# A change to a kernel

A Trainium2 kernel in Tile for eight cores. Each change is traced through the code before it is run; then its result is given, and at the end why.

## The inputs

From the reference program:

~~~python
D_MODEL = 1024
BATCH = 1
SEQ = 512
DEPTH = 1
HEAD_DIM = 64
MIX_WIDTH = D_MODEL
FOX_WIDTH = MIX_WIDTH // 2
SB_WIDTH = MIX_WIDTH - FOX_WIDTH
N_FOX_HEADS = FOX_WIDTH // HEAD_DIM
N_SB_HEADS = SB_WIDTH // HEAD_DIM
IN_PROJ_WIDTH = 3 * FOX_WIDTH + 3 * SB_WIDTH + N_FOX_HEADS
Q_BLOCK = 128
N_MEM = 256
N_XATTN_HEADS = 4
XATTN_HEAD_DIM = D_MODEL // N_XATTN_HEADS
N_GROUPS = 4
EXPERTS_PER_GROUP = 4
N_EXPERTS = N_GROUPS * EXPERTS_PER_GROUP
TOP_K_IN_GROUP = 2
D_FF_EXPERT = D_MODEL // 4
EPS = 1e-6
kernel_name = "hymba_fox_stickbreak_hmoe_layer"
_drawn_inputs = setup_float32
def setup_float32(seed: int = 0) -> dict:
    key = jax.random.key(0)
    ks = jax.random.split(key, 24)
    f32 = jnp.float32
    nrm = lambda k, shape, scale: jax.random.normal(k, shape, f32) * scale
    gain = lambda k, shape: 1.0 + 0.02 * jax.random.normal(k, shape, f32)
    L = DEPTH
    return {
        "x": jax.random.normal(ks[0], (BATCH, SEQ, D_MODEL), f32),
        "mem": jax.random.normal(ks[1], (BATCH, N_MEM, D_MODEL), f32),
        "norm_mix": gain(ks[2], (L, D_MODEL)),
        "w_in": nrm(ks[3], (L, D_MODEL, IN_PROJ_WIDTH), D_MODEL ** -0.5),
        "b_forget": 3.0 + 0.5 * jax.random.normal(ks[4], (L, N_FOX_HEADS), f32),
        "norm_fox_out": gain(ks[5], (L, FOX_WIDTH)),
        "norm_sb_out": gain(ks[6], (L, SB_WIDTH)),
        "w_out": nrm(ks[7], (L, MIX_WIDTH, D_MODEL), MIX_WIDTH ** -0.5),
        "norm_xattn": gain(ks[8], (L, D_MODEL)),
        "norm_mem": gain(ks[9], (L, D_MODEL)),
        "w_xq": nrm(ks[10], (L, D_MODEL, D_MODEL), D_MODEL ** -0.5),
        "w_xkv": nrm(ks[11], (L, D_MODEL, 2 * D_MODEL), D_MODEL ** -0.5),
        "w_xo": nrm(ks[12], (L, D_MODEL, D_MODEL), D_MODEL ** -0.5),
        "norm_ffn": gain(ks[13], (L, D_MODEL)),
        "w_router_group": nrm(ks[14], (L, D_MODEL, N_GROUPS), D_MODEL ** -0.5),
        "b_router_group": nrm(ks[15], (L, N_GROUPS), 0.01),
        "w_router_expert": nrm(ks[16], (L, D_MODEL, N_EXPERTS), D_MODEL ** -0.5),
        "b_router_expert": nrm(ks[17], (L, N_EXPERTS), 0.01),
        "w_exp_gate": nrm(ks[18], (L, N_EXPERTS, D_MODEL, D_FF_EXPERT), D_MODEL ** -0.5),
        "w_exp_up": nrm(ks[19], (L, N_EXPERTS, D_MODEL, D_FF_EXPERT), D_MODEL ** -0.5),
        "w_exp_down": nrm(ks[20], (L, N_EXPERTS, D_FF_EXPERT, D_MODEL), D_FF_EXPERT ** -0.5),
        "norm_final": gain(ks[21], (D_MODEL,)),
    }
def setup_float32(seed=0):
    import zlib
    import numpy as np
    out = dict(_drawn_inputs(seed))
    spreads = {}
    factors = {'norm_fox_out': 3.122,
     'norm_sb_out': 3.081,
     'norm_xattn': 8.0,
     'norm_mem': 8.0,
     'norm_ffn': 2.87,
     'b_router_group': 64.0,
     'b_router_expert': 6.866,
     'norm_final': 7.56}
    for name, (base, spread) in spreads.items():
        noise = np.random.default_rng([zlib.crc32(name.encode()), seed]).standard_normal(out[name].shape)
        drawn = base * np.exp(spread * noise) if base else spread * noise
        out[name] = __import__('jax').numpy.asarray(drawn.astype(out[name].dtype))
    for name, factor in factors.items():
        out[name] = (out[name] * factor).astype(out[name].dtype)
    return out
def setup_inputs():
    return {k: jnp.asarray(v).astype(jnp.bfloat16) for k, v in setup_float32(0).items()}
~~~

## The kernel

This version passes the check below.

~~~python
import contextlib
import numpy as np
import ml_dtypes
import concourse.bass as bass
import concourse.tile as tile
from concourse import mybir
BF = mybir.dt.bfloat16
H16 = mybir.dt.float16
F32 = mybir.dt.float32
FR = mybir.dt.float32r
ACT = mybir.ActivationFunctionType
ALU = mybir.AluOpType
AX = mybir.AxisListType
GROUPS = [list(range(8))]
ALL8 = ("core_a", "core_b", "hbm")
PAIRS = ("core_b", "hbm", "core_a")
EPS = 1e-6
NEG = -1e30
def input_shard_spec():
    return {
        "mem": (None, ALL8, None),
        "b_forget": (None, ALL8),
        "w_xo": (None, ("core_a", "core_b"), "hbm"),
        "w_exp_gate": (None, PAIRS, None, None),
        "w_exp_up": (None, PAIRS, None, None),
        "w_exp_down": (None, PAIRS, None, None),
    }
def _tables():
    i = np.arange(128)
    r, c = i[:, None], i[None, :]
    ident = (r == c).astype(np.float32)
    mask_qk = np.where(c > r, NEG, 0.0)
    mask_kq = np.where(r > c, NEG, 0.0)
    mask_sb = np.where(r >= c, NEG, 0.0)
    ones = np.ones((128, 128))
    blk = (r // 64 == c // 64).astype(np.float32)
    tb = np.concatenate([mask_qk, mask_kq, mask_sb, ones, blk], axis=1)
    e0 = np.zeros((128, 128))
    e0[:, 0] = i == 0
    ntri = np.where(r >= c, -1.0, 0.0)
    row0 = np.where(r == 0, 1.0, 0.0) * np.ones((128, 128))
    tf = np.concatenate([e0, ntri, -ones, ones, row0], axis=1)
    bf = ml_dtypes.bfloat16
    upto = (r <= c)[:64, :64].astype(np.float32)
    slot = np.ones((64, 1)) * (1 + np.arange(64))[None, :]
    ts = np.concatenate([upto, slot], axis=1)
    fold = (r // 2 == c // 2).astype(np.float32)
    return ident.astype(bf), ident.astype(np.float32), tb.astype(bf), tf.astype(np.float32), ts.astype(bf), fold
def kernel(tc, ins, outs):
    nc = tc.nc
    out = outs[0]
    V, S, T, P, Y = nc.vector, nc.scalar, nc.tensor, nc.gpsimd, nc.sync
    idb_d, idf_d, tb_d, tf_d, ts_d, fold_d = (nc.inline_tensor(a, name=n) for a, n in zip(
        _tables(), ("idb_const", "idf_const", "tb_const", "tf_const", "ts_const", "fold_const")))
    ET = mybir.EngineType
    es = contextlib.ExitStack()
    with es:
        cp_ = es.enter_context(tc.sbuf_pool(name="const", bufs=1))
        wp = es.enter_context(tc.sbuf_pool(name="work", bufs=1))
        ps = es.enter_context(tc.psum_pool(name="ps", bufs=8))
        def sb(shape, dt, name, tag=None):
            return wp.tile(shape, dt, name=name, tag=tag or name)
        def cb_(shape, dt, name):
            return cp_.tile(shape, dt, name=name)
        def bank(name, shape=None, dt=F32):
            return ps.tile(shape or [128, 512], dt, name=name, tag="bank")
        @contextlib.contextmanager
        def collective(shared_outs, sems):
            with tc.collective(replica_groups=GROUPS, shared_outs=shared_outs, sems=sems) as cc:
                def send(dst, src, sem, repeat=None, rearrange=None):
                    if repeat:
                        inc = cc.remote_dma_broadcast_einops(dst, src, remote_sem=cc.sems[sem], repeat=repeat)
                    else:
                        inc = cc.remote_dma_broadcast_einops(dst, src, remote_sem=cc.sems[sem], rearrange=rearrange)
                    return lambda: cc.wait_inc(cc.sems[sem], inc, acquire=[dst])
                yield cc, send
        def mm(o, l, r, start, stop=True):
            T.matmul(o, lhsT=l, rhs=r, start=start, stop=stop, skip_group_check=True)
        epst = cb_([128, 1], F32, "epst")
        V.memset(epst[:], EPS)
        def rstd(dst, src, n, name):
            t = sb(list(dst.shape), F32, f"rstd_{name}")
            S.activation(t[:], src, ACT.Ln, scale=1.0 / n, bias=epst[0:dst.shape[0], :])
            S.activation(dst, t[:], ACT.Exp, scale=-0.5)
        LNEXP = "natural_log_exp_and_others"
        es.enter_context(tc.manual_schedule(engines={ET.PE, ET.Activation, ET.DVE, ET.SP}))
        mraw = cb_([32, 1024], BF, "mraw")
        Y.dma_start(out=mraw[:], in_=ins["mem"][0])
        xraw = sb([128, 4, 1024], BF, "xraw")
        for i in range(4):
            Y.dma_start(out=xraw[:, i, :], in_=ins["x"][0, i * 128:(i + 1) * 128, :])
        idb = cb_([128, 128], BF, "idb")
        S.dma_start(out=idb[:], in_=idb_d[:, :])
        ident = idb[:]
        gst0 = cb_([16, 128], BF, "gst0")
        for i, n in enumerate(["norm_mix", "norm_mem"]):
            S.dma_start(out=gst0[i * 8:(i + 1) * 8, :], in_=ins[n][0].rearrange("(k p) -> k p", p=128))
        idf = cb_([128, 128], F32, "idf")
        P.dma_start(out=idf[:], in_=idf_d[:, :])
        identF = idf[:]
        identR = idf[:].bitcast(FR)
        S.preload_act_table_set(LNEXP)
        pid = Y.partition_id()
        w_in = ins["w_in"][0].rearrange("(k p) n -> p k n", p=128)
        wraw = sb([128, 8, 385], BF, "wraw")
        for j, base in enumerate((512, 2048, 0, 1536)):
            Y.dma_start(out=wraw[:, :, j * 64:(j + 1) * 64], in_=w_in[:, :, bass.ds(pid * 64 + base, 64)])
        Y.dma_start(out=wraw[:, :, 384:385], in_=w_in[:, :, bass.ds(pid + 3072, 1)], allow_slow_non_contiguous=True)
        tb = cb_([128, 640], BF, "tb")
        Y.dma_start(out=tb[:], in_=tb_d[:, :])
        mask_qk, mask_kq, mask_sb, ones, blk = (tb[:, i * 128:(i + 1) * 128] for i in range(5))
        for j, base in enumerate((1024, 2560)):
            Y.dma_start(out=wraw[:, :, 256 + j * 64:320 + j * 64], in_=w_in[:, :, bass.ds(pid * 64 + base, 64)])
        w_xkv = ins["w_xkv"][0].rearrange("(k p) n -> p k n", p=128)
        wkv = cb_([128, 8, 384], BF, "wkv")
        Y.dma_start(out=wkv[:, :, 0:128], in_=w_xkv[:, :, bass.ds(pid * 128, 128)])
        tf = cb_([128, 640], F32, "tf")
        Y.dma_start(out=tf[:], in_=tf_d[:, :])
        e0F = tf[:, 0:128]
        ntri, nones, onesR, row0 = (tf[:, i * 128:(i + 1) * 128].bitcast(FR) for i in range(1, 5))
        xown = cb_([64, 1024], BF, "xown")
        Y.dma_start(out=xown[:], in_=ins["x"][0, bass.ds(pid * 64, 64), :])
        Y.dma_start(out=wkv[:, :, 128:384], in_=w_xkv[:, :, bass.ds((pid // 2) * 256 + 1024, 256)])
        wxo = cb_([128, 2, 512], BF, "wxo")
        Y.dma_start(out=wxo[:], in_=ins["w_xo"][0].rearrange("(k p) n -> p k n", p=128))
        wout = cb_([128, 8, 1024], BF, "wout")
        Y.dma_start(out=wout[0:64, :, :], in_=ins["w_out"][0, 0:512, :].rearrange("(k p) n -> p k n", p=64))
        Y.dma_start(out=wout[64:128, :, :], in_=ins["w_out"][0, 512:1024, :].rearrange("(k p) n -> p k n", p=64))
        gstage = cb_([32, 128], BF, "gstage")
        for i, n in enumerate(["norm_xattn", "norm_ffn"]):
            P.dma_start(out=gstage[i * 8:(i + 1) * 8, :], in_=ins[n][0].rearrange("(k p) -> k p", p=128))
        P.dma_start(out=gstage[16:24, :], in_=ins["norm_final"].rearrange("(k p) -> k p", p=128))
        P.dma_start(out=gstage[24:32, 0:64], in_=ins["norm_fox_out"][0].rearrange("(k p) -> k p", p=64))
        P.dma_start(out=gstage[24:32, 64:128], in_=ins["norm_sb_out"][0].rearrange("(k p) -> k p", p=64))
        bfr = cb_([1, 1], BF, "bfr")
        P.dma_start(out=bfr[:], in_=ins["b_forget"][:, :])
        crow = sb([1, 512], F32, "crow")
        zrow = sb([1, 512], F32, "zrow")
        va = sb([128, 4, 128], F32, "va")
        vb = sb([128, 4, 128], F32, "vb")
        junk = sb([128, 1024], BF, "junk")
        junk2 = sb([128, 1024], BF, "junk2")
        msq = sb([32, 1024], BF, "msq")
        ssx = sb([128, 4], F32, "ssx")
        ssm = sb([32, 1], F32, "ssm")
        rsm = sb([32, 1], F32, "rsm")
        ms = sb([32, 1024], F32, "ms")
        qxz = sb([128, 8, 128], H16, "qxz")
        wz = cb_([128, 512], BF, "wz")
        V.memset(wz[:], 0.0)
        crr32 = sb([128, 512], F32, "crr")
        V.memset(crr32[:], 0.0)
        kk32 = sb([128, 512], F32, "kk")
        kb32 = sb([128, 512], F32, "kb")
        V.memset(kk32[64:128, :], 0.0)
        V.memset(kb32[0:64, :], 0.0)
        kk, kb_ = kk32[:].bitcast(FR), kb32[:].bitcast(FR)
        V.memset(zrow[:], 0.0)
        V.tensor_tensor_reduce(msq[:], mraw[:], mraw[:], 1.0, 0.0, ALU.mult, ALU.add, ssm[:])
        def keep_warm(n):
            warm = bank("warm")
            for _ in range(n):
                mm(warm[:], wz[:, 0:128], wz[:], True)
        keep_warm(9)
        g0p = bank("g0p", [128, 16], BF)
        T.transpose(g0p[:], gst0[:], ident[0:16, 0:16])
        g_mm = cb_([128, 16], F32, "g_mm")
        V.memset(va[:], 1.0)
        V.memset(vb[:], 0.0)
        V.tensor_copy(g_mm[:], g0p[:])
        g_mix, g_mem = g_mm[:, 0:8], g_mm[:, 8:16]
        S.activation(junk[:], xraw[:, 0, :], ACT.Square, accum_out=ssx[:, 0:1])
        S.activation(junk[:], xraw[:, 1, :], ACT.Square, accum_out=ssx[:, 1:2])
        rstd(rsm[:], ssm[:], 1024, "m")
        S.activation(junk[:], xraw[:, 3, :], ACT.Square, accum_out=ssx[:, 3:4])
        uT = sb([128, 8, 512], FR, "uT", "big16")
        tps = [bank(f"tp{b}", [128, 2, 512], BF) for b in range(4)]
        def x_transposes(i):
            for k in range(8):
                T.transpose(tps[k // 2][:, k % 2, i * 128:(i + 1) * 128], xraw[:, i, k * 128:(k + 1) * 128], ident)
        x_transposes(0)
        x_transposes(1)
        x_transposes(2)
        x_transposes(3)
        keep_warm(3)
        V.tensor_tensor_reduce(junk2[:], xraw[:, 2, :], xraw[:, 2, :], 1.0, 0.0, ALU.mult, ALU.add, ssx[:, 2:3])
        V.tensor_scalar(ms[:], mraw[:], rsm[:], None, op0=ALU.mult)
        mtp = bank("mtp", [128, 8, 32])
        for k in range(8):
            T.transpose(mtp[:, k, :], ms[:, k * 128:(k + 1) * 128], identF[0:32, 0:32])
        rsx = sb([128, 4], F32, "rsx")
        rsxh = sb([128, 2, 4], BF, "rsxh")
        def evict(k):
            S.activation(uT[:, k, :], tps[k // 2][:, k % 2, :], ACT.Copy, scale=g_mix[:, k:k + 1])
            V.tensor_scalar(uT[:, 4 + k, :], tps[2 + k // 2][:, k % 2, :], g_mix[:, 4 + k:5 + k], None, op0=ALU.mult)
        evict(0)
        rstd(rsx[:], ssx[:], 1024, "x")
        evict(1)
        V.tensor_copy(rsxh[:, 0], rsx[:])
        V.tensor_tensor(rsxh[:, 1], rsx[:], rsxh[:, 0], op=ALU.subtract)
        evict(2)
        evict(3)
        m32 = sb([128, 8, 32], F32, "m32")
        V.tensor_tensor(m32[:], mtp[:], g_mem.unsqueeze(2).to_broadcast([128, 8, 32]), op=ALU.mult)
        wf = sb([128, 8, 385], FR, "wf", "w12")
        for j in range(4):
            P.tensor_copy(wf[:, :, j * 64:(j + 1) * 64], wraw[:, :, j * 64:(j + 1) * 64])
        P.tensor_copy(wf[:, :, 384:385], wraw[:, :, 384:385])
        P.tensor_copy(wf[:, :, 256:384], wraw[:, :, 256:384])
        mhl = sb([128, 8, 2, 32], H16, "mhl")
        P.tensor_copy(mhl[:, :, 0, :], m32[:])
        P.tensor_tensor(mhl[:, :, 1, :], m32[:], mhl[:, :, 0, :], op=ALU.subtract)
        mnT = sb([128, 8, 8, 2, 32], H16, "mnT", "t8a")
        mnTv = mnT[:].rearrange("p r k h t -> p r (k h t)")
        with collective([mnTv], 1) as (cc, send):
            send(mnTv, mhl[:].rearrange("p k h t -> p (k h t)"), 0, repeat="R p f -> S p R f")()
        KO = (0, 4, 1, 5, 2, 6, 3, 7)
        def proj(p, c0, c1, n0=0, n1=8):
            for n_ in range(n0, n1):
                k = KO[n_]
                mm(p, wf[:, k, c0:c1], uT[:, k, :], n_ == 0, n_ == 7)
        qq = sb([128, 512], FR, "qq")
        vT = sb([128, 512], FR, "vT")
        frow = sb([1, 512], F32, "frow")
        pk, pq = bank("pk"), bank("pq")
        rsp = bank("rsp")
        proj(pk[:], 0, 128, 0, 4)
        for t in range(2):
            for i in range(4):
                mm(rsp[:, i * 128:(i + 1) * 128], rsxh[:, t, i:i + 1].to_broadcast([128, 128]), ident, t == 0 and i == 0)
        proj(pk[:], 0, 128, 4, 8)
        proj(pq[:], 128, 256)
        rsb = sb([128, 512], F32, "rsb")
        S.copy(rsb[:], rsp[:])
        S.preload_act_table(ACT.Softplus)
        V.scalar_tensor_tensor(kb_[64:128, :], pk[64:128, :], 0.125, rsb[64:128, :], ALU.mult, ALU.mult)
        V.scalar_tensor_tensor(kk[0:64, :], pk[0:64, :], 0.125, rsb[0:64, :], ALU.mult, ALU.mult)
        bneg = sb([1, 1], F32, "bneg")
        V.tensor_scalar(bneg[:], bfr[:], -1.0, None, op0=ALU.mult)
        V.tensor_tensor(qq[:], pq[:], rsb[:], op=ALU.mult)
        pf_ = bank("pf_", [1, 512])
        proj(pf_[:], 384, 385)
        z0, z1, z2 = bank("z0"), bank("z1"), bank("z2")
        zt = [z0[:, 0:512], z1[:, 0:384], z2[:, 0:256], z1[:, 384:512]]
        spz = sb([128, 1280], FR, "spz")
        off = [0, 512, 896, 1152]
        spv = [spz[:, off[i]:off[i] + 512 - 128 * i] for i in range(4)]
        for kb in (0, 1, 3, 2):
            mm(zt[kb], kb_[:, kb * 128:(kb + 1) * 128], qq[:, kb * 128:512], kb != 3)
            mm(zt[kb][:, 0:128], ident, mask_sb, False)
        V.tensor_tensor(frow[:], pf_[:], rsb[0:1, :], op=ALU.mult)
        S.activation(spv[0], zt[0], ACT.Softplus)
        S.activation(frow[:], frow[:], ACT.Softplus, scale=-1.0, bias=bneg[:])
        V.tensor_tensor_scan(crow[:], frow[:], zrow[:], 0.0, ALU.add, ALU.add)
        crr = crr32[:].bitcast(FR)
        V.tensor_copy(crr[0:1, :], crow[:])
        for kb in (3, 1, 2):
            S.activation(spv[kb], zt[kb], ACT.Softplus)
        S.preload_act_table_set(LNEXP)
        s1a, s1b, s1c = bank("s1a"), bank("s1b"), bank("s1c")
        s1 = [s1b[:, 384:512], s1c[:, 0:256], s1b[:, 0:384], s1a[:, 0:512]]
        SO = (3, 1, 2, 0)
        for i in SO:
            n = (i + 1) * 128
            mm(s1[i], qq[:, i * 128:n], kk[:, 0:n], i != 0)
        for i in SO:
            mm(s1[i][:, i * 128:(i + 1) * 128], ident, mask_qk, False)
        Kf = sb([128, 8, 2, 256], H16, "Kf", "xraw")
        og = sb([128, 8, 64], F32, "og")
        VWf = sb([128, 8, 2, 512], H16, "VWf", "big16")
        Kfv = Kf[:].rearrange("p r h f -> p r (h f)")
        VWfv = VWf[:].rearrange("p r h f -> p r (h f)")
        col_b = collective([Kfv, og[:], VWfv], 3)
        cc, send = col_b.__enter__()
        pv = bank("pv")
        proj(pv[:], 256, 384, 0, 4)
        cps = bank("cps", [128, 4])
        for i in range(4):
            T.transpose(cps[:, i:i + 1], crow[:, i * 128:(i + 1) * 128], identF[0:1, 0:1])
        cc_ = sb([128, 4], F32, "cc_")
        V.tensor_copy(cc_[:], cps[:])
        mx = sb([128, 4], F32, "mx")
        nm = sb([128, 4], BF, "nm")
        for i in SO:
            n = (i + 1) * 128
            mm(s1[i], row0, crr[:, 0:n], False)
        for i in SO:
            V.tensor_reduce(mx[:, i:i + 1], s1[i], axis=AX.X, op=ALU.max)
        V.tensor_scalar(nm[:], mx[:], -1.0, None, op0=ALU.mult)
        proj(pv[:], 256, 384, 4, 8)
        V.tensor_tensor(vT[:], pv[:], rsb[:], op=ALU.mult)
        wxq = sb([128, 8, 1024], BF, "wxq")
        def load_wxq(k0, k1):
            Y.dma_start(out=wxq[:, k0:k1], in_=ins["w_xq"][0, k0 * 128:k1 * 128].rearrange("(k p) n -> p k n", p=128))
        V.tensor_copy(wxq[0:1, 0, 0:1], vT[0:1, 0:1])
        for k0 in (0, 2):
            load_wxq(k0, k0 + 2)
        pz = sb([128, 1280], FR, "pz")
        pzv = [pz[:, off[i]:off[i] + 512 - 128 * i] for i in range(4)]
        for kbs in ((3, 1), (2,), (0,)):
            for kb in kbs:
                mm(zt[kb], ntri, spv[kb], False)
                for k2 in range(kb + 1, 4):
                    mm(zt[kb][:, (k2 - kb) * 128:], nones, spv[k2], False)
            for kb in kbs:
                S.activation(pzv[kb], zt[kb], ACT.Exp)
        pf = sb([128, 1280], FR, "pf")
        pfv = [pf[:, off[i]:off[i] + 512 - 128 * i] for i in range(4)]
        s2 = [bank("s2") for _ in range(4)]
        def fox_p(kb):
            n = 512 - 128 * kb
            mm(s2[kb][:, 0:n], kk[:, kb * 128:(kb + 1) * 128], qq[:, kb * 128:512], True)
            mm(s2[kb][:, 0:128], ident, mask_kq, False)
            for i in range(kb, 4):
                mm(s2[kb][:, (i - kb) * 128:(i - kb + 1) * 128], nm[:, i:i + 1].to_broadcast([128, 128]), ident, False)
            S.activation(pfv[kb], s2[kb][:, 0:n], ACT.Exp, bias=cc_[:, kb:kb + 1])
        fox_p(0)
        vtp = bank("vtp", [128, 4, 128])
        for i in range(4):
            mm(vtp[:, i, :], vT[:, i * 128:(i + 1) * 128], identR, i == 0)
        var = va[:].bitcast(FR)
        vbr = vb[:].bitcast(FR)
        V.tensor_copy(vb[:, :, 64:128], vtp[:, :, 64:128])
        V.tensor_copy(va[:, :, 0:64], vtp[:, :, 0:64])
        for kb in range(1, 4):
            fox_p(kb)
        oT = sb([128, 8, 64], F32, "oT")
        oTf = oT[:].rearrange("p a b -> p (a b)")
        po = bank("po")
        pob = bank("pob")
        for kb in range(4):
            mm(pob[:, kb * 128:512], vbr[:, kb, :], pzv[kb], kb == 0)
        V.tensor_copy(oTf[64:128, :], pob[64:128, :])
        for kb in range(4):
            mm(po[:, kb * 128:512], var[:, kb, :], pfv[kb], kb == 0)
        rden = sb([64, 512], F32, "rden")
        halves = (slice(0, 256), slice(256, 512))
        for cs in halves:
            S.activation(rden[:, cs], po[64:128, cs], ACT.Ln)
        for cs in halves:
            S.activation(rden[:, cs], rden[:, cs], ACT.Exp, scale=-1.0)
            V.tensor_tensor(oTf[0:64, cs], po[0:64, cs], rden[:, cs], op=ALU.mult)
        wait_o = send(og[:], oT[:], 1, rearrange="R p S t -> S p R t")
        wait_o()
        hb = [bank("ha", [128, 4, 64]), bank("hb", [128, 4, 64])]
        def hc(c):
            return hb[c // 4][:, c % 4, :]
        for c in range(8):
            mm(hc(c), xown[:, c * 128:(c + 1) * 128], ident[0:64, 0:64], c % 4 == 0)
        gps = bank("gps", [128, 32], BF)
        G = cb_([128, 32], F32, "G")
        T.transpose(gps[:], gstage[:], ident[0:32, 0:32])
        V.tensor_copy(G[:], gps[:])
        g_xat, g_ffn, g_fin, g_o = (G[:, i * 8:(i + 1) * 8] for i in range(4))
        V.tensor_copy(wxq[0:1, 4, 0:1], og[0:1, 0, 0:1])
        for k0 in (4, 6):
            load_wxq(k0, k0 + 2)
        V.memset(qxz[:], 0.0)
        pkm = bank("pkm", [128, 256])
        n_mm = 0
        for k in range(8):
            for t in range(2):
                mm(pkm[:], wkv[:, k, 0:128], mnT[:, :, k, t, :], n_mm == 0)
                n_mm += 1
        khl = sb([128, 2, 256], H16, "khl")
        V.tensor_copy(khl[:, 0, :], pkm[:])
        V.tensor_tensor(khl[:, 1, :], pkm[:], khl[:, 0, :], op=ALU.subtract)
        wait_k = send(Kfv, khl[:].rearrange("p h f -> p (h f)"), 0, repeat="R p f -> S p R f")
        pvt = bank("pvt", [128, 2, 256])
        def pvt_mm(d):
            for k in range(8):
                mm(pvt[:, d, :], wkv[:, k, 128 + d * 128:256 + d * 128], mnT[:, :, k, 0, :], d == 0 and k == 0)
        pvt_mm(0)
        pvt_mm(1)
        wait_k()
        osq = sb([128, 8, 64], BF, "osq", "rsb")
        S.activation(osq[:], og[:], ACT.Square)
        t1 = sb([128, 8, 64], F32, "t1", "kk")
        P.tensor_tensor(t1[:], og[:], g_o.unsqueeze(2).to_broadcast([128, 8, 64]), op=ALU.mult)
        vt = sb([128, 2, 256], H16, "vt")
        S.copy(vt[:], pvt[:])
        pso = bank("pso", [128, 64])
        for r in range(8):
            mm(pso[:], blk, osq[:, r, :], r == 0)
        rso = sb([128, 64], F32, "rso")
        rstd(rso[:], pso[:], 512, "o")
        vw = sb([128, 2, 512], H16, "vw")
        for j in range(2):
            pvw = bank("pvw")
            for d in range(2):
                mm(pvw[:], vt[:, d, j * 128:(j + 1) * 128], wxo[:, d, :], d == 0)
            S.copy(vw[:, j, :], pvw[:])
        wait_v = send(VWfv, vw[:].rearrange("p h f -> p (h f)"), 2, repeat="R p f -> S p R f")
        wait_v()
        col_b.__exit__(None, None, None)
        wr = cb_([128, 8, 20], BF, "wr")
        rb = cb_([64, 20], BF, "rb")
        wg = cb_([128, 2, 8, 256], BF, "wg")
        wu = cb_([128, 2, 8, 256], BF, "wu")
        wd = cb_([128, 2, 2, 1024], BF, "wd")
        rsob = rso[:].unsqueeze(1).to_broadcast([128, 8, 64])
        onh = sb([128, 8, 64], H16, "onh")
        onl = sb([128, 8, 64], H16, "onl")
        on32 = sb([128, 8, 64], F32, "on32", "qq")
        V.tensor_tensor(onh[:], t1[:], rsob, op=ALU.mult)
        P.tensor_tensor(on32[:], t1[:], rsob, op=ALU.mult)
        V.tensor_tensor(onl[:], on32[:], onh[:], op=ALU.subtract)
        V.tensor_copy(wr[0:1, 0, 0:1], onh[0:1, 0, 0:1])
        Y.dma_start(out=wr[:, :, 0:4], in_=ins["w_router_group"][0].rearrange("(k p) n -> p k n", p=128), allow_slow_non_contiguous=True)
        Y.dma_start(out=wr[:, :, 4:20], in_=ins["w_router_expert"][0].rearrange("(k p) n -> p k n", p=128), allow_slow_non_contiguous=True)
        Y.dma_start(out=rb[:, 0:4], in_=ins["b_router_group"][:, :].to_broadcast([64, 4]))
        Y.dma_start(out=rb[:, 4:20], in_=ins["b_router_expert"][:, :].to_broadcast([64, 16]))
        ts = cb_([64, 128], BF, "ts")
        upto, slotno = ts[:, 0:64], ts[:, 64:128]
        Y.dma_start(out=ts[:], in_=ts_d[:, :])
        fold = sb([128, 128], F32, "fold", "junk2")
        Y.dma_start(out=fold[:], in_=fold_d[:, :])
        gfb_ = sb([128, 512], BF, "gfb", "junk")
        for dh in range(2):
            Y.dma_start(out=gfb_[dh::2, :],
                        in_=ins["norm_final"][dh * 512:(dh + 1) * 512].unsqueeze(0).to_broadcast([64, 512]))
        def load_gu(e):
            Y.dma_start(out=wg[:, e], in_=ins["w_exp_gate"][0, e].rearrange("(k p) n -> p k n", p=128))
            Y.dma_start(out=wu[:, e], in_=ins["w_exp_up"][0, e].rearrange("(k p) n -> p k n", p=128))
        load_gu(0)
        def out_mm(a):
            for c in range(8):
                for k in range(8):
                    mm(hc(c), wout[:, k, c * 128:(c + 1) * 128], a[:, k, :], False)
        out_mm(onh)
        out_mm(onl)
        hx32 = sb([128, 8, 64], F32, "hx32", "vT")
        hxh = sb([128, 8, 64], H16, "hxh")
        hxl = sb([128, 8, 64], H16, "hxl")
        sq2 = sb([128, 8, 64], BF, "sq2")
        for b in range(2):
            sl = slice(4 * b, 4 * b + 4)
            gxb = g_xat[:, sl].unsqueeze(2).to_broadcast([128, 4, 64])
            V.tensor_tensor(hxh[:, sl, :], hb[b][:], gxb, op=ALU.mult)
            V.tensor_tensor(hx32[:, sl, :], hb[b][:], gxb, op=ALU.mult)
            S.activation(sq2[:, sl, :], hb[b][:], ACT.Square)
            V.tensor_tensor(hxl[:, sl, :], hx32[:, sl, :], hxh[:, sl, :], op=ALU.subtract)
        pxq = [bank("pxqa", [128, 4, 64]), bank("pxqb", [128, 4, 64])]
        def xq(half, a, k0, k1, first=False):
            for c in range(4):
                for k in range(k0, k1):
                    cc = 4 * half + c
                    mm(pxq[half][:, c, :], wxq[:, k, cc * 128:(cc + 1) * 128], a[:, k, :], first and c == 0 and k == 0)
        xq(0, hxh, 0, 4, True)
        xq(1, hxh, 0, 4, True)
        xq(0, hxh, 4, 8)
        pss2 = bank("pss2", [128, 64])
        for c in range(8):
            mm(pss2[:], ones, sq2[:, c, :], c == 0, c == 7)
        xq(0, hxl, 0, 8)
        xq(1, hxh, 4, 8)
        xq(1, hxl, 0, 8)
        rsx2 = sb([128, 64], F32, "rsx2")
        rstd(rsx2[:], pss2[:], 1024, "2")
        rsx3 = sb([128, 64], F32, "rsx3")
        V.tensor_scalar(rsx3[:], rsx2[:], 0.0625, None, op0=ALU.mult)
        V.tensor_copy(wg[0:1, 1, 0, 0:1], rsx3[0:1, 0:1])
        load_gu(1)
        qx32 = sb([128, 8, 64], F32, "qx32", "qx32")
        qxl = sb([128, 8, 64], H16, "qxl")
        rs3b = rsx3[:].unsqueeze(1).to_broadcast([128, 4, 64])
        pl = bank("pl", [128, 2, 256])
        plt = [bank("plt0", [128, 2, 2, 64]), bank("plt1", [128, 2, 2, 64])]
        started = [False, False]
        for hf in range(2):
            sl = slice(4 * hf, 4 * hf + 4)
            qz = qxz[:, sl, hf * 64:hf * 64 + 64]
            V.tensor_tensor(qz, pxq[hf][:], rs3b, op=ALU.mult)
            V.tensor_tensor(qx32[:, sl, :], pxq[hf][:], rs3b, op=ALU.mult)
            V.tensor_tensor(qxl[:, sl, :], qx32[:, sl, :], qz, op=ALU.subtract)
            for par in range(2):
                for d in range(2):
                    c = 2 * (2 * hf + par) + d
                    mm(pl[:, par, :], qxz[:, c, :], Kf[:, c, 0, :], hf == 0 and par == 0 and d == 0)
        for hf in range(2):
            for kt, lo in ((0, 0), (1, 0), (0, 1)):
                for par in range(2):
                    for j in range(2):
                        for d in range(2):
                            c = 2 * (2 * hf + par) + d
                            q_ = qxl[:, c, :] if lo else qxz[:, c, hf * 64:hf * 64 + 64]
                            mm(plt[par][:, j, hf, :], Kf[:, c, kt, j * 128:(j + 1) * 128], q_, not started[par])
                            started[par] = True
        xmx = sb([128, 2], F32, "xmx")
        V.tensor_reduce(xmx[:], pl[:], axis=AX.X, op=ALU.max)
        xnm = sb([128, 2], BF, "xnm")
        V.tensor_scalar(xnm[:], xmx[:], -1.0, None, op0=ALU.mult)
        wrf = sb([128, 8, 20], F32, "wrf")
        V.tensor_copy(wrf[:], wr[:])
        pxt = sb([128, 2, 2, 128], H16, "pxt")
        pxn = sb([128, 2, 2, 128], H16, "pxn")
        rxd = sb([128, 2, 128], F32, "rxd")
        for par in range(2):
            for j in range(2):
                mm(plt[par][:, j].rearrange("p a b -> p (a b)"), xnm[:, par:par + 1].to_broadcast([128, 128]), ident, False)
            S.activation(pxt[:, par], plt[par][:].rearrange("p j a b -> p j (a b)"), ACT.Exp)
        pxd = [bank("pxd0", [128, 128]), bank("pxd1", [128, 128])]
        for par in range(2):
            for j in range(2):
                mm(pxd[par][:], ones, pxt[:, par, j, :], j == 0, j == 1)
            S.activation(rxd[:, par], pxd[par][:], ACT.Ln)
            S.activation(rxd[:, par], rxd[:, par], ACT.Exp, scale=-1.0)
            V.tensor_tensor(pxn[:, par], pxt[:, par], rxd[:, par].unsqueeze(1).to_broadcast([128, 2, 128]), op=ALU.mult)
        keep_warm(2)
        def vw_mm(par, half):
            for c in range(4 * half, 4 * half + 4):
                for hf in range(2):
                    for j in range(2):
                        mm(hc(c), VWf[:, 2 * (2 * hf + par) + half, j, (c % 4) * 128:(c % 4) * 128 + 128],
                           pxn[:, par, j, hf * 64:hf * 64 + 64], False)
        vw_mm(0, 0)
        vw_mm(0, 1)
        vw_mm(1, 0)
        vw_mm(1, 1)
        CAP = 32
        ug = sb([128, 2, 8, 4, CAP], BF, "ug", "w12")
        gtall = sb([128, 8, 2 * CAP], BF, "gtall", "pf")
        yrecv = sb([128, 4, 8, 2, CAP], BF, "yrecv", "t8a")
        big = sb([128, 2, 2048], BF, "big", "big16")
        usend = big[:, 0].rearrange("p (h m g k s) -> p h m g k s", h=2, m=2, g=4, k=4)
        ysend = big[:, 1].rearrange("p (q r c t) -> p q r c t", q=4, r=8, c=2)
        second = sb([128, 4096], BF, "second", "xraw")
        ug2 = second[:, 0:2048].rearrange("p (h r k t) -> p h r k t", h=2, r=8, k=4)
        gtall2 = second[:, 2048:2048 + 8 * (2 * CAP)].rearrange("p (r f) -> p r f", r=8)
        yrecv2 = sb([128, 4, 8, 2, CAP], BF, "yrecv2", "wraw")
        gsend = sb([128, 2, 4, 2 * CAP], BF, "gsend")
        sgall = sb([128, 4, 8 * CAP], BF, "sgall", "spz")
        hidall = sb([128, 4, 8, CAP], BF, "hidall", "pz")
        ysm = sb([128, 8, 128], BF, "ysm", "t1")
        ofg = sb([128, 8, 512], BF, "ofg", "wxq")
        rsg = sb([128, 8], F32, "rsg")
        flg = sb([128, 8], F32, "flg")
        col_c = collective([t.rearrange(d) for t, d in (
            (ug[:], "p h r k t -> p (h r k t)"), (gtall[:], "p r f -> p (r f)"), (yrecv[:], "p q r c t -> p (q r c t)"),
            (yrecv2[:], "p q r c t -> p (q r c t)"), (ofg[:], "p r d -> p (r d)"))] + [second[:], rsg[:], flg[:]], 11)
        CC, send = col_c.__enter__()
        def batch(sem):
            incs, dsts = [], []
            def send_(dst, src, _, rearrange=None, repeat=None):
                kw = dict(rearrange=rearrange) if rearrange else dict(repeat=repeat)
                incs.append(CC.remote_dma_broadcast_einops(dst, src, remote_sem=CC.sems[sem], **kw))
                dsts.append(dst)
                return lambda: None
            return send_, lambda: CC.wait_inc(CC.sems[sem], sum(incs), acquire=dsts)
        h3g = sb([128, 8, 64], F32, "h3g", "vb")
        h3 = sb([128, 4, 64, 2], F32, "h3", "va")
        sq3 = sb([128, 8, 64], BF, "sq3")
        for b in range(2):
            sl = slice(4 * b, 4 * b + 4)
            V.tensor_tensor(h3g[:, sl, :], hb[b][:], g_ffn[:, sl].unsqueeze(2).to_broadcast([128, 4, 64]), op=ALU.mult)
            S.activation(sq3[:, sl, :], hb[b][:], ACT.Square)
        V.tensor_copy(wd[0:1, 0, 0, 0:1], h3g[0:1, 4, 0:1])
        for e in range(2):
            Y.dma_start(out=wd[:, e], in_=ins["w_exp_down"][0, e].rearrange("(k p) n -> p k n", p=128))
        prt = bank("prt", [64, 32])
        for b in range(2):
            for k in range(4 * b, 4 * b + 4):
                mm(prt[:, 0:20], h3g[:, k, :], wrf[:, k, :], k == 0)
            for c in range(4 * b, 4 * b + 4):
                mm(prt[:, 20:21], sq3[:, c, :], ones[:, 0:1], False)
        ptok = [bank("ptok0", [64, 512]), bank("ptok1", [64, 512])]
        for k in range(8):
            T.transpose(ptok[k // 4][:, (k % 4) * 128:(k % 4) * 128 + 128], h3g[:, k, :], identF)
        for b in range(2):
            S.copy(h3[:, :, :, b], hb[b][:])
        rs3 = sb([64, 1], F32, "rs3")
        rstd(rs3[:], prt[:, 20:21], 1024, "3")
        lg = sb([64, 20], F32, "lg")
        V.scalar_tensor_tensor(lg[:], prt[:, 0:20], rs3[:], rb[:], ALU.mult, ALU.add)
        utok = sb([64, 1024], BF, "utok", "kb")
        S.mul(utok[:, 0:512], ptok[0][:], rs3[:])
        S.mul(utok[:, 512:1024], ptok[1][:], rs3[:])
        gm = sb([64, 1], F32, "gm")
        V.tensor_reduce(gm[:], lg[:, 0:4], axis=AX.X, op=ALU.max)
        ingr = sb([64, 4], BF, "ingr")
        V.tensor_scalar(ingr[:], lg[:, 0:4], gm[:], None, op0=ALU.is_ge)
        outgr = sb([64, 4], BF, "outgr")
        V.tensor_scalar(outgr[:], lg[:, 0:4], gm[:], 512.0, op0=ALU.is_lt, op1=ALU.mult)
        pos = bank("pos", [128, 8])
        mm(pos[:, 4:8], ones[0:64, :], ingr[:], True)
        mm(pos[0:64, 0:4], upto, ingr[:], False)
        mm(pos[0:64, 0:4], ident[0:64, 0:64], outgr[:], False)
        htok = [bank("htok0", [128, 256]), bank("htok1", [128, 256])]
        def residual(c):
            mm(htok[c // 2][:, (c % 2) * 128:(c % 2) * 128 + 128], h3[:, c].rearrange("p a b -> p (a b)"), identF, c % 2 == 0)
        residual(0)
        residual(1)
        sel = sb([64, 2, 4, CAP], BF, "sel")
        def select(t, src):
            V.tensor_tensor(sel[:, t], slotno[:, t * CAP:(t + 1) * CAP].unsqueeze(1).to_broadcast([64, 4, CAP]),
                            src.unsqueeze(2).to_broadcast([64, 4, CAP]), op=ALU.is_equal)
            return sel[:, t].rearrange("p g s -> p (g s)")
        sel0 = select(0, pos[0:64, 0:4])
        cm = sb([128, 1], F32, "cm")
        V.tensor_reduce(cm[:], pos[:, 4:8], axis=AX.X, op=ALU.max)
        send(flg[:].unsqueeze(2), cm[:], 10, repeat="R p f -> S p R f")()
        posm = sb([64, 4], F32, "posm")
        V.tensor_copy(posm[:], pos[0:64, 0:4])
        def gather(sl, ug, send):
            for h in range(2):
                for m in range(2):
                    gu = bank("gu", [128, 4, 4, CAP])
                    for k in range(4):
                        mm(gu[:, k].rearrange("p g s -> p (g s)"), utok[:, (4 * h + k) * 128:(4 * h + k) * 128 + 128], sl, k == 0)
                    (V.tensor_copy if m else S.copy)(usend[:, h, m].rearrange("p g k s -> p k g s"), gu[:])
                send(ug[:, h].rearrange("p r k t -> p r (k t)"), usend[:, h].rearrange("p m g k s -> p (m g) (k s)"), h,
                     rearrange="R p S f -> S p R f")()
        gather(sel0, ug, send)
        residual(2)
        residual(3)
        keep_warm(2)
        fl = sb([1, 1], F32, "fl")
        fli = sb([1, 1], mybir.dt.int32, "fli")
        V.tensor_reduce(fl[:], flg[0:1, :], axis=AX.X, op=ALU.max)
        V.tensor_copy(fli[:], fl[:])
        gmn = sb([64, 1], F32, "gmn")
        V.tensor_scalar(gmn[:], gm[:], -1.0, None, op0=ALU.mult)
        ge = sb([64, 4], F32, "ge")
        gs = sb([64, 1], F32, "gs")
        S.activation(ge[:], lg[:, 0:4], ACT.Exp, bias=gmn[:], accum_out=gs[:])
        gpen = sb([64, 4], F32, "gpen")
        V.tensor_scalar(gpen[:], lg[:, 0:4], gm[:], NEG, op0=ALU.is_lt, op1=ALU.mult)
        el = sb([64, 16], F32, "el")
        V.tensor_tensor(el[:].rearrange("p (g e) -> p g e", g=4), lg[:, 4:20].rearrange("p (g e) -> p g e", g=4),
                        gpen[:].unsqueeze(2).to_broadcast([64, 4, 4]), op=ALU.add)
        t8 = sb([64, 8], F32, "t8")
        V.max(t8[:], el[:])
        n1 = sb([64, 1], F32, "n1")
        V.tensor_scalar(n1[:], t8[:, 0:1], -1.0, None, op0=ALU.mult)
        ee = sb([64, 16], F32, "ee")
        S.activation(ee[:], el[:], ACT.Exp, bias=n1[:])
        e2 = sb([64, 1], F32, "e2")
        S.activation(e2[:], t8[:, 1:2], ACT.Exp, bias=n1[:])
        den = sb([64, 1], F32, "den")
        V.tensor_scalar(den[:], e2[:], 1.0, gs[:], op0=ALU.add, op1=ALU.mult)
        rdn = sb([64, 1], F32, "rdn")
        V.reciprocal(rdn[:], den[:])
        em = sb([64, 16], F32, "em")
        V.tensor_scalar(em[:], el[:], t8[:, 1:2], rdn[:], op0=ALU.is_ge, op1=ALU.mult)
        eg = sb([64, 16], F32, "eg")
        V.tensor_tensor(eg[:], em[:], ee[:], op=ALU.mult)
        gi = sb([64, 4], F32, "gi")
        V.tensor_reduce(gi[:], eg[:].rearrange("p (g e) -> p e g", g=4), axis=AX.X, op=ALU.add)
        gib = sb([64, 4], BF, "gib")
        V.tensor_copy(gib[:], gi[:])
        def gates(sl, gtall, send):
            pg_ = bank("pg_", [128, 2, 2, 4, CAP])
            for x in range(4):
                mm(pg_[:, x // 2, x % 2].rearrange("p g s -> p (g s)"), gib[:, x:x + 1].to_broadcast([64, 128]), sl, x == 0)
            for m in range(2):
                V.tensor_copy(gsend[:, m, :, 0:2 * CAP].rearrange("p g (e s) -> p e g s", e=2), pg_[:, m])
            send(gtall, gsend[:].rearrange("p m g f -> p (m g) f"), 2, rearrange="R p S f -> S p R f")()
        def sel_spread(t):
            sx = sb([64, 2, 4, 2, CAP], BF, "selx")
            V.memset(sx[:], 0.0)
            for a in range(2):
                V.tensor_copy(sx[:, a, :, a], sel[:, t])
            return sx
        def sel_tokens(sx, name):
            pst = bank("pst", [128, 2, 2, 64], BF)
            for a in range(2):
                for gp in range(2):
                    T.transpose(pst[:, gp, a], sx[:, a, 2 * gp:2 * gp + 2].rearrange("p g a s -> p (g a s)"), ident[0:64, 0:64])
            st = sb([128, 2, 128], BF, name)
            V.tensor_copy(st[:].rearrange("p g (t a) -> p g a t", a=2), pst[:])
            return st
        def ffn_mm(p, w, e, f, h, ug=ug):
            for k in range(4):
                mm(p[:], w[:, e, 4 * h + k, f * 128:(f + 1) * 128], ug[:, h, :, k, :], h == 0 and k == 0, h == 1 and k == 3)
        def silu(e, f, pg):
            sg = sgall[:, 2 * e + f, :].rearrange("p (r s) -> p r s", r=8)
            S.activation(sg, pg[:], ACT.Silu)
        def gated(e, f, pu, gtall=gtall):
            i = 2 * e + f
            sg = sgall[:, i, :].rearrange("p (r s) -> p r s", r=8)
            V.tensor_tensor(sg, sg, gtall[:, :, e * CAP:(e + 1) * CAP], op=ALU.mult)
            V.tensor_tensor(hidall[:, i], pu[:], sg, op=ALU.mult)
        def ffn(e, f, ug=ug, gtall=gtall):
            pg, pu = bank("pg", [128, 8, CAP]), bank("pu", [128, 8, CAP])
            for p, w in ((pg, wg), (pu, wu)):
                for h in range(2):
                    ffn_mm(p, w, e, f, h, ug)
                if w is wg:
                    silu(e, f, pg)
            gated(e, f, pu, gtall)
        def down(q0, n, yr, send):
            pys = [[bank("py", [128, 8, CAP]) for _ in range(2)] for _ in range(n)]
            for i0, i1 in ((0, 3), (3, 4)):
                for j in range(n):
                    q = q0 + j
                    for a in range(2):
                        c = q + 4 * a
                        for i in range(i0, i1):
                            mm(pys[j][a][:], wd[:, i // 2, i % 2, c * 128:(c + 1) * 128], hidall[:, i], i == 0, i == 3)
                    if i1 == 4:
                        S.copy(ysend[:, q, :, 0], pys[j][0][:])
                        V.tensor_copy(ysend[:, q, :, 1], pys[j][1][:])
                        send(yr[:, q].rearrange("p r c t -> p r (c t)"), ysend[:, q].rearrange("p r c t -> p r (c t)"), 3 + q,
                             rearrange="R p S f -> S p R f")()
        def slots(q, yr):
            yp = bank("yp", [128, 2, 128])
            for gp in range(2):
                for m in range(2):
                    r = 4 * m + 2 * gp
                    mm(yp[:, gp], yr[:, q, r:r + 2].rearrange("p r c t -> p (r c t)"), ident, gp == 0 and m == 0)
            (S.copy if q == 3 else V.tensor_copy)(ysm[:, 2 * q:2 * q + 2], yp[:])
        def scatter(q, st):
            for a in range(2):
                mm(htok[q // 2][:, (q % 2) * 128:(q % 2) * 128 + 128], st[:, a], ysm[:, 2 * q + a], False)
        longest = nc.values_load(fli[0:1, 0:1], min_val=0, max_val=64)
        with tc.If(longest > CAP):
            send_u, wait_u = batch(8)
            send_y, wait_y = batch(9)
            sel1 = select(1, posm[:])
            gather(sel1, ug2, send_u)
            gates(sel1, gtall2, send_u)
            wait_u()
            selT1 = sel_tokens(sel_spread(1), "selT1")
            for e in range(2):
                for f in range(2):
                    ffn(e, f, ug2, gtall2)
            for q in range(4):
                down(q, 1, yrecv2, send_y)
            wait_y()
            for q in range(4):
                slots(q, yrecv2)
                scatter(q, selT1)
        S.preload_act_table(ACT.Silu)
        first = [[bank("pg", [128, 8, CAP]), bank("pu", [128, 8, CAP])] for _ in range(2)]
        for f in range(2):
            for p, w in zip(first[f], (wg, wu)):
                ffn_mm(p, w, 0, f, 0)
        gates(sel0, gtall[:], send)
        sx0 = sel_spread(0)
        for f in range(2):
            for p, w in zip(first[f], (wg, wu)):
                ffn_mm(p, w, 0, f, 1)
                if w is wg:
                    silu(0, f, p)
        for f in range(2):
            gated(0, f, first[f][1])
        selT0 = sel_tokens(sx0, "selT0")
        for f in range(2):
            ffn(1, f)
        S.preload_act_table_set(LNEXP)
        down(0, 2, yrecv, send)
        down(2, 1, yrecv, send)
        down(3, 1, yrecv, send)
        ofu = sb([128, 512], BF, "ofu", "rden")
        ofv = [ofg[:, :, q * 128:(q + 1) * 128] for q in range(4)]
        sqf = sb([128, 512], BF, "sqf")
        ssf = sb([128, 4], F32, "ssf")
        pf1 = bank("pf1", [128, 1])
        incs = []
        for q in range(4):
            slots(q, yrecv)
        for b in range(2):
            for q in (2 * b, 2 * b + 1):
                scatter(q, selT0)
            cb = slice(b * 256, b * 256 + 256)
            V.tensor_tensor(ofu[:, cb], htok[b][:], gfb_[:, cb], op=ALU.mult)
            for q in (2 * b, 2 * b + 1):
                incs.append(CC.remote_dma_broadcast_einops(ofv[q], ofu[:, q * 128:(q + 1) * 128], remote_sem=CC.sems[7], repeat="R p f -> S p R f"))
            S.activation(sqf[:, cb], htok[b][:], ACT.Square, accum_out=ssf[:, b:b + 1])
        for b in range(2):
            mm(pf1[:], fold[:], ssf[:, b:b + 1], b == 0, b == 1)
        rsf = sb([128, 1], F32, "rsf")
        rstd(rsf[:], pf1[:], 1024, "f")
        incs.append(CC.remote_dma_broadcast_einops(rsg[:].unsqueeze(2), rsf[:], remote_sem=CC.sems[7], repeat="R p f -> S p R f"))
        CC.wait_inc(CC.sems[7], sum(incs), acquire=[rsg[:], ofg[:].rearrange("p r d -> p (r d)")])
        outv = out[0].rearrange("(r p) (h d) -> (p h) r d", p=64, h=2)
        for r in range(8):
            if r in (3, 7):
                S.mul(ofg[:, r, :], ofg[:, r, :], rsg[:, r:r + 1])
            else:
                V.tensor_scalar(ofg[:, r, :], ofg[:, r, :], rsg[:, r:r + 1], None, op0=ALU.mult)
            if r % 2:
                Y.dma_start(out=outv[:, r - 1:r + 1, :], in_=ofg[:, r - 1:r + 1, :])
        col_c.__exit__(None, None, None)
~~~

## The check

Each version is built for the chip and then run in the instruction-level simulator with its race detector on. The run must end, and the outputs must be finite and agree with the reference within bounds. A version can fail by a data race, a semaphore race, a deadlock, NaN or inf, wrong values, a read of memory that it has not written, or a refusal by the build. The simulator fills memory that was never written with NaN and refuses most reads of bytes that still belong to an earlier tile. Tile gives a tile its slot at its first write; tiles of one tag take their slots in the order in which the code first writes them, while other ready work may be reordered; a deadlock over slots is found when the kernel is built.

## Change 1, to the kernel above

~~~diff
--- before.py
+++ after.py
@@ -613,7 +613,6 @@
         gather(sel0, ug, send)
         residual(2)
         residual(3)
-        keep_warm(2)
         fl = sb([1, 1], F32, "fl")
         fli = sb([1, 1], mybir.dt.int32, "fli")
         V.tensor_reduce(fl[:], flg[0:1, :], axis=AX.X, op=ALU.max)
@@ -712,6 +711,10 @@
         def scatter(q, st):
             for a in range(2):
                 mm(htok[q // 2][:, (q % 2) * 128:(q % 2) * 128 + 128], st[:, a], ysm[:, 2 * q + a], False)
+        first = [[bank("pg", [128, 8, CAP]), bank("pu", [128, 8, CAP])] for _ in range(2)]
+        for f in range(2):
+            for p in first[f]:
+                mm(p[:].rearrange("p r s -> p (r s)"), wz[:, 0:128], wz[:, 0:256], True)
         longest = nc.values_load(fli[0:1, 0:1], min_val=0, max_val=64)
         with tc.If(longest > CAP):
             send_u, wait_u = batch(8)
@@ -731,7 +734,6 @@
                 slots(q, yrecv2)
                 scatter(q, selT1)
         S.preload_act_table(ACT.Silu)
-        first = [[bank("pg", [128, 8, CAP]), bank("pu", [128, 8, CAP])] for _ in range(2)]
         for f in range(2):
             for p, w in zip(first[f], (wg, wu)):
                 ffn_mm(p, w, 0, f, 0)
~~~

### Trace

1. The diff, hunk by hunk.
 - Hunk 1 drops `keep_warm(2)` after `residual(3)`: one PSUM tile `warm` (tag "bank") and two matmuls on `wz`.
 - Hunk 2 puts the four `first` tiles (tag "bank", [128, 8, 32] F32) before `values_load`, each written by one matmul of `wz[:, 0:128]` against `wz[:, 0:256]` with start True.
 - Hunk 3 drops the old creation of `first` after `preload_act_table(ACT.Silu)`. The loops that use it stay.

2. Removed block. `warm` is written in `keep_warm` and read nowhere, and its matmuls carry no wait that anything else uses. `fl` and `fli` are computed on the Vector engine from `flg`, received through sem 10 by the earlier `send(flg[:]...)()`. Nothing downstream took a value from `warm`.

3. Legality of the new matmul. `wz` is BF [128, 512], zeroed by `V.memset(wz[:], 0.0)` early in the program, and it sits in the const pool, so its bytes never change hands. Stationary is 128 by 128, moving is 128 by 256. The output `p[:].rearrange("p r s -> p (r s)")` is 128 by 256 F32, 1 KiB in a 2 KiB bank. Contraction is 128 on both sides. The loop variables `p` and `f` hide nothing later code needs.

4. Does the earlier zero write spoil the later sum? After the If, `ffn_mm(p, w, 0, f, 0)` starts with `h == 0 and k == 0`, so its first matmul has start True. The Trainium skill's PSUM page says such a matmul clears the written bits over the bank and overwrites. The trips k = 1, 2, 3, and later h = 1, k = 0..3, add to that. The write covers all 256 columns and 128 partitions, so the zeros would be replaced in any case. Both writes are on TensorE, whose matmuls complete in program order according to the skill's TensorE page.

5. Can four banks be had before the If? The tag has 8 slots. Live there are `htok[0]` and `htok[1]`, in use until the end. `hb` was last read by `S.copy(h3...)`. `prt` was last read by `rstd(rs3...)` and `lg`, `ptok` by the two `S.mul`, and `pos` by `sel0`, `cm` and `posm`. The four `gu` tiles are freed by their copies to `usend`. All those readers precede the new matmuls in the code, and none of them waits on a later PE instruction. So 2 + 4 = 6 banks become held, with 2 left.

6. Does the If fit in 2 banks, given that it had 6 before? By trips:
 - `gather(sel1, ...)`: four `gu` tiles, each filled by 4 matmuls and then copied by S (m = 0) or V (m = 1). The third waits for the first copy, which depends only on the first tile.
 - `gates`: one `pg_`, freed by two V copies.
 - `sel_tokens`: one `pst`, freed by a V copy.
 - `ffn`: `pg` then `pu`, exactly 2. On the second trip `pg` takes the slot freed by the first `silu`, and `pu` the one freed by `gated`. `gated` needs `gtall2`, for which `wait_u()` came earlier. The last trip, e = 1, f = 1, is the same.
 - `down(q, 1, ...)`: n = 1, so two `py` tiles; i = 0..2 goes into each in turn, then i = 3, then S and V copies free both. q = 0 needs both `ffn` tiles back, and their readers come earlier. q = 3 waits for the copies of q = 2.
 - `slots` uses one `yp`; `scatter` writes `htok`, already held.
 The peak is exactly 2, so no bank is asked for whose release lies behind the request.

7. Would a ring order of slots break this? `htok` already outlives far more than eight later tiles of this tag in the code, so the tag cannot be a strict ring of eight. The 2-bank count stands.

8. After the If: `gates(sel0...)` takes one of the two free banks, and `selT0`'s `pst` takes one, by which time all four `first` tiles have been written. `silu` frees the two `pg`, `gated` the two `pu`, then `ffn(1, f)` follows. `down(0, 2)` needs four banks: 8 minus two `htok` leaves six, and every `first` and `ffn` tile has its reader before it. Peak stays at eight or under.

9. Collisions and semaphores. A `first` bank is touched by nothing in the If, since its slot is not released until `silu` or `gated`. Its former readers are ordered through the slot release. Sems 8, 9, 2 and 3 keep their sends and waits unchanged.

10. Weighing: the riskiest access is `ffn` or `down` in the If with two free banks; it closes because each request follows, in code, the S or V reads that free both. The zero writes close on start True. The forecast is a pass, with some doubt left over slot handling around the conditional.

Verdict before the run: it passes the check (chance of passing: 88 in 100).

### Result

The version deadlocked.

~~~text
concourse.bass_interp.DeadlockException: Deadlock detected!
Tile gu_1202 (needed by I-1200, BassTileConditionalBlock from kernel.py::719) is waiting for a slot of tag 'bank' of pool 'ps' (bufs=8); only 6 of that tag's slots are held (by htok0_1103, htok1_1104, pg_1178, pg_1180, pu_1179, pu_1181), but this control-flow block can't start until as many are free as its body uses.
If the tiles on a line above must be live at the same time, raise bufs= for their tag or give some of them another tag.
Core 0, ins I-1417, InstLoadActFuncSet from kernel.py::736 deadlocked waiting for instruction I-1200, BassTileConditionalBlock from kernel.py::719 to start in instruction I-1417
Core 0, ins I-1418, InstMatmult from kernel.py::78 deadlocked waiting for instruction I-1200, BassTileConditionalBlock from kernel.py::719 to start in instruction I-1418
Core 0, ins I-1419, InstMatmult from kernel.py::78 deadlocked waiting for instruction I-1418, InstMatmult from kernel.py::78 to start in instruction I-1419
Core 0, ins I-1420, InstMatmult from kernel.py::78 deadlocked waiting for instruction I-1419, InstMatmult from kernel.py::78 to start in instruction I-1420
Core 0, ins I-1426, InstMatmult from kernel.py::78 deadlocked waiting for instruction I-1425, InstMatmult from
~~~

## Why change 1 failed

Another version passed the same check. Against the failing version (the hunks that bear on the fault; 4 others are left out):

~~~diff
--- before.py
+++ after.py
@@ -707,21 +713,17 @@
                 for m in range(2):
                     r = 4 * m + 2 * gp
                     mm(yp[:, gp], yr[:, q, r:r + 2].rearrange("p r c t -> p (r c t)"), ident, gp == 0 and m == 0)
-            (S.copy if q == 3 else V.tensor_copy)(ysm[:, 2 * q:2 * q + 2], yp[:])
+            (S.copy if q in (1, 3) else V.tensor_copy)(ysm[:, 2 * q:2 * q + 2], yp[:])
         def scatter(q, st):
             for a in range(2):
                 mm(htok[q // 2][:, (q % 2) * 128:(q % 2) * 128 + 128], st[:, a], ysm[:, 2 * q + a], False)
-        first = [[bank("pg", [128, 8, CAP]), bank("pu", [128, 8, CAP])] for _ in range(2)]
-        for f in range(2):
-            for p in first[f]:
-                mm(p[:].rearrange("p r s -> p (r s)"), wz[:, 0:128], wz[:, 0:256], True)
         longest = nc.values_load(fli[0:1, 0:1], min_val=0, max_val=64)
         with tc.If(longest > CAP):
             send_u, wait_u = batch(8)
             send_y, wait_y = batch(9)
             sel1 = select(1, posm[:])
             gather(sel1, ug2, send_u)
-            gates(sel1, gtall2, send_u)
+            gates(gate_weights(), sel1, gtall2, send_u)
             wait_u()
             selT1 = sel_tokens(sel_spread(1), "selT1")
             for e in range(2):
@@ -734,10 +736,12 @@
                 slots(q, yrecv2)
                 scatter(q, selT1)
         S.preload_act_table(ACT.Silu)
+        gib = gate_weights()
+        first = [[bank("pg", [128, 8, CAP]), bank("pu", [128, 8, CAP])] for _ in range(2)]
         for f in range(2):
             for p, w in zip(first[f], (wg, wu)):
                 ffn_mm(p, w, 0, f, 0)
-        gates(sel0, gtall[:], send)
+        gates(gib, sel0, gtall[:], send)
         sx0 = sel_spread(0)
         for f in range(2):
             for p, w in zip(first[f], (wg, wu)):
~~~

The two new loops, `for p in first[f]:` with `mm(p[:].rearrange("p r s -> p (r s)"), wz[:, 0:128], wz[:, 0:256], True)`, are the first writes of the two `pg` and two `pu` tiles. A tile takes its slot at its first write, so these four take banks ahead of `with tc.If(longest > CAP):`. With `htok0` and `htok1` that is 6 of 8 held and 2 free.

The message states the deciding rule: the control-flow block "can't start until as many are free as its body uses". It stops at `gu_1202`, in the body's `gather(sel1, ug2, send_u)`. The body's exact need is not printed. It exceeds 2, and the 6 left beside `htok` in the passing kernel suffice.

The held banks cannot come back. Their releases follow `silu(0, f, p)` and `gated(0, f, first[f][1])`, written after the If. The message shows the later activation-table load I-1417 and matmul I-1418 both waiting for I-1200, the block. The block waits for slots, and the slots wait for work behind the block.

The first hunk shown deletes the early tiles and their `wz` writes; the second creates `first` after `S.preload_act_table(ACT.Silu)`. The four tiles are then first written by `ffn_mm` behind the If, as in the kernel before the change. That cures the cycle.

On a chip. The build stops while the instructions are being ordered, so no program exists and nothing reaches a chip.

The trace in hindsight. Step 6 went wrong: "The peak is exactly 2, so no bank is asked for whose release lies behind the request." It assumed that the body takes and returns banks one at a time as it runs, as straight-line code may. Two is only the least the body could live on. The block must find enough slots free before it starts, and `gather` alone writes four `gu` tiles; the refusal with two banks free shows that the builder asks for more than two.

Step 5's count, 6 held and 2 left, matches the message. Step 9 even noted that a `first` slot "is not released until `silu` or `gated`", both behind the If, but never set that against the block's start. Step 7 ruled out a ring and then let "The 2-bank count stands" rest on step 6. Step 10 repeats the error: "it closes because each request follows, in code, the S or V reads that free both" again lets the body start with two free banks and recycle them. The printed code showed four long-lived tiles first written before a conditional and read only after it. Steps 3 and 4, on legality and the start flag, hold.

To carry over. When a change moves the first write of PSUM tiles ahead of a `tc.If` and their last readers stay behind it, do not count the free slots of the tag against the smallest number the block's body could recycle: the block can ask for more than that at its start.
